# A change to a kernel

A Trainium2 kernel in raw Bass. Each change is traced through the code before it is run; then its result is given, and at the end why.

## The inputs

From the reference program:

~~~python
D_MODEL = 2048
BATCH = 1
SEQ = 512
DEPTH = 2
GRID_W = 64
HEAD_DIM = 128
A_HEADS = 8
A_KV_HEADS = 2
B_HEADS = 4
B_Q_LORA = 512
B_KV_LORA = 256
B_NOPE = 128
B_ROPE = 64
B_V = 128
C_HEADS = 4
WIN_ROWS = 8
WIN_COLS = 16
D_MIX = A_HEADS * HEAD_DIM + B_HEADS * B_V + C_HEADS * HEAD_DIM
Q_BLOCK = 128
ROPE_THETA = 10000.0
NORM_EPS = 1e-6
IN_SPLITS = (
    A_HEADS * HEAD_DIM,
    A_KV_HEADS * HEAD_DIM,
    A_KV_HEADS * HEAD_DIM,
    A_HEADS * HEAD_DIM,
    B_Q_LORA,
    B_KV_LORA,
    B_ROPE,
    B_HEADS * B_V,
    C_HEADS * HEAD_DIM,
    C_HEADS * HEAD_DIM,
    C_HEADS * HEAD_DIM,
    C_HEADS * HEAD_DIM,
)
D_IN = sum(IN_SPLITS)
D_MIX_2 = D_MODEL
EPS = 1e-6
SWA_HEAD_DIM = 64
SWA_HEADS = D_MIX_2 // 2 // SWA_HEAD_DIM
SWA_KV_HEADS = 4
SWA_GROUP = SWA_HEADS // SWA_KV_HEADS
SWA_WIDTH = SWA_HEADS * SWA_HEAD_DIM
SWA_KV_WIDTH = SWA_KV_HEADS * SWA_HEAD_DIM
WINDOW = 128
ROT_DIM = SWA_HEAD_DIM // 4
ROPE_THETA_2 = 500000.0
SG_GROUPS = 8
def setup_inputs(seed=0):
    out = dict(first_inputs(seed))
    for name, value in second_inputs(seed + 1).items():
        if name != "x":
            out[name + "_2"] = value
    return out
def setup_inputs(seed=0):
    import zlib
    import numpy as np
    out = dict(_drawn_inputs(seed))
    spreads = {}
    factors = {'b_mod_2': 4.894,
     'g_post_2': 4.7,
     'swa_sinks_2': 37.338,
     'sg_b_2': 4.845,
     'sg_ln_g_2': 8.0,
     'sg_ln_b_2': 47.18,
     'gla_b_gate_2': 6.691,
     'gla_norm_g_2': 5.774}
    for name, (base, spread) in spreads.items():
        noise = np.random.default_rng([zlib.crc32(name.encode()), seed]).standard_normal(out[name].shape)
        drawn = base * np.exp(spread * noise) if base else spread * noise
        out[name] = __import__('jax').numpy.asarray(drawn.astype(out[name].dtype))
    for name, factor in factors.items():
        out[name] = (out[name] * factor).astype(out[name].dtype)
    return out
~~~

## The kernel

This version passes the check below. Parts that the changes do not touch are left out, as marked.

~~~python
from contextlib import ExitStack
import numpy as np
import concourse.bass as bass
from concourse import mybir
F32 = mybir.dt.float32
F32R = mybir.dt.float32r
I32 = mybir.dt.int32
ALU = mybir.AluOpType
ACT = mybir.ActivationFunctionType
AX = mybir.AxisListType
P = 128
SEQ = 512
TT = SEQ // P
DM = 2048
KC = DM // P
PW = 512
ND = KC // 2
RS, RH = 2, 4
NOUT = DM // PW
NIN, NIN2 = 12, 11
NINS = NIN, NIN2
NP, NP2 = NIN + NOUT, NIN2 + NOUT
# ... lines 23 to 25 left out
B_Q, B_KV, B_NOPE, B_ROPE, B_V = 512, 256, 128, 64, 128
# ... lines 27 to 29 left out
B_CKV_W = B_KV + B_ROPE
# ... lines 31 to 38 left out
MASKED = -1e30
S_H, S_KV, S_D, ROT = 16, 4, 64, 16
S_SC = S_D ** -0.5
# ... lines 42 to 47 stand in the diff
class Count:
    def __init__(self, sem, per, credit=0):
        self.sem, self.per, self.credit = sem, per, credit
        self.made = 0
    def at(self, blk, l, n):
        return l * self.per[blk] + (self.credit + n + (2 * self.per[0] if blk else 0))
# ... lines 54 to 58 left out
def tables():
    t = np.arange(SEQ)
    row, col = t // GRID_W, t % GRID_W
    def axial(width):
        n = width // 2
# ... lines 64 to 71 left out
        return np.ascontiguousarray(out.reshape(2, TT, P, width).transpose(2, 0, 1, 3))
# ... lines 73 to 78 left out
def tables_2():
# ... lines 80 to 89 left out
    for n in range(LEVELS):
        half = CHUNK >> (n + 1)
        m = t // (2 * half) * (2 * half) + half - 1
        sums[:, n, :] = ((u > m) & (u <= t)) | ((u > t) & (u <= m))
        masks[:, n, :] = (u // (2 * half) == t // (2 * half)) & (u // half % 2 == 0) & (t // half % 2 == 1)
# ... lines 95 to 100 left out
def build(nc, io, only_first=False):
    with ExitStack() as ctx:
# ... lines 103 to 106 left out
        sb_at = {}
        def sb(name, shape, dt=F32, at=None):
            size = int(np.prod(shape[1:])) * 4
            offset = place[0] if at is None else at
            t = nc.alloc_sbuf_tensor_at(name, shape, dt, offset=offset, align_bytes=4)
            if at is None:
                sb_at[name] = offset
                place[0] += size
                assert place[0] <= base + arena_bytes, (name, place[0] - base)
            return t
# ... lines 117 to 122 left out
        whi = sb("whi", [P, RH, 2, PW], F32R)
        wlo = sb("wlo", [P, RH, 2, PW], F32R)
        zone_at = place[0]
# ... lines 126 to 132 stand in the diff
        rows = sb("rows", [P, P])
        cols = sb("cols", [P, 96])
        csil = sb("csil", [P, KC])
        ctmp = sb("ctmp", [P, KC])
        ones = sb("ones", [P, 2])
# ... lines 138 to 144 left out
        wmod_at = sb_at["wmod"]
# ... lines 146 to 154 left out
        mv = sb("mv", [P, TT, 2], at=wmod_at + 2304)
        decay = sb("decay", [P, 2, 8], at=wmod_at + 2336)
        es = sb("es", [P, 4], at=wmod_at + 2400)
# ... lines 158 to 163 stand in the diff
            size = int(np.prod(shape))
            names = "abcd"[:len(shape)]
            v = of[:, first:first + size]
            if len(shape) == 1:
                return v
            return v.rearrange(f"p ({' '.join(names)}) -> p {' '.join(names)}",
                               **{n: s for n, s in zip(names, shape)})
        xs = view(0, TT, DM)
# ... lines 172 to 175 left out
        bank = [ctx.enter_context(nc.psum_tensor(f"bank{i}", [P, 512], F32)) for i in range(8)]
        LIN, JOB, OUTB, SCORE, TURN = bank[0:4], bank[0:2], bank[2:4], bank[4:6], bank[6:8]
# ... lines 178 to 180 left out
        MSUM = bank[7]
        rpb_dram = nc.dram_tensor("rpb_pad", (2 * C_H * RPB_R, RPB_P), F32, kind="Internal").ap()
# ... lines 183 to 188 left out
        def count(name, per1, per2=None, credit=0):
            return Count(sem(name), (per1, per1 if per2 is None else per2), credit)
# ... lines 191 to 198 left out
        w_landed = [count(f"w_landed{s}", 16 * NP * ND // RS, 16 * NP2 * ND // RS) for s in range(RS)]
        hi_done = count("hi_done", NP * ND, NP2 * ND)
        lo_done = count("lo_done", NP * ND, NP2 * ND, credit=RS)
        w_used = count("w_used", NP * (ND - 1), NP2 * (ND - 1), credit=RH - 1)
        lin_done = count("lin_done", NP * TT, NP2 * TT, credit=1)
        lin_free = [count(f"lin_free{t}", NP, NP2, credit=1) for t in range(TT)]
        xp_done = count("xp_done", 2 * KC)
        xp_hi = count("xp_hi", 2 * KC)
        xp_free = count("xp_free", 2 * KC, credit=4)
        J1, J2 = 46, 39
        job_done = count("job_done", J1, J2)
        job_ev = count("job_ev", J1, J2, credit=2)
        score_done = count("score_done", UNITS)
        max_done = count("max_done", UNITS)
        exp_done = count("exp_done", UNITS, credit=2)
        turn_done = count("turn_done", UNITS, credit=4)
        pt_done = count("pt_done", UNITS, credit=2)
        pv_done = count("pv_done", UNITS, credit=4)
        fin_done = count("fin_done", UNITS, credit=2)
        sq_done = count("sq_done", TT + TT * NOUT, TT + TT * NOUT)
        tanh_done = count("tanh_done", 16, 16)
        prep = count("prep", 15, 18, credit=TT)
# ... lines 221 to 242 left out
        ajob_ev = count("ajob_ev", 0, 17, credit=2)
# ... lines 244 to 252 left out
        end_in = count("end_in", 16, 16)
        gain_in = count("gain_in", 16, 16 * 3)
        x_saved = count("x_saved", 16 * TT)
# ... lines 256 to 262 stand in the diff
        aside = {}
        def apart(eng):
            if eng not in aside:
                aside[eng] = sem(f"aside{len(aside)}")
            eng.sem_inc(aside[eng], 1)
        block = ctx.enter_context(nc.Block())
        qT_c, kT_c, v_c = view(ZT, C_H, SEQ), view(ZK, C_H, SEQ), view(ZV, TT, PW)
        g_c = view(ZQ, C_H, GM, GRID_W)
        q_a, kv_a = view(ZQ, TT, A_H * HD), view(ZV, TT, 2 * A_KV * HD)
        qT_a, kT_a = view(ZT, 4, SEQ), view(ZK, A_KV, SEQ)
        cq_b, ckv_b = view(ZQ, TT, B_Q), view(ZV, TT, B_CKV_W)
        wuq, wukv = view(PP, 4, 768), view(ZK, 2, 1024)
# ... lines 275 to 294 left out
        BR_C = dict(name="C", first=0, heads=C_H, scores=scores_c, v=lambda h, kt: v_c[:, kt, h * HD:(h + 1) * HD],
                    y=Y_C, j0=1)
        BR_A = dict(name="A", first=16, heads=A_H, scores=scores_a,
                    v=lambda h, kt: kv_a[:, kt, (A_KV + h // 4) * HD:(A_KV + h // 4 + 1) * HD], y=0, j0=9)
        BR_B = dict(name="B", first=48, heads=B_H, scores=scores_b, v=lambda h, kt: v_b[:, kt, h * HD:(h + 1) * HD],
                    y=Y_B, j0=19)
        def turn_job(srcs, width, dst, scale=1.0):
            return ("turn", srcs, width, dst, scale)
# ... lines 303 to 313 left out
        JOBS_B1 = [turn_job([cq_b[:, t, tok(r)] for t in range(TT)], P, cqT[:, r, :], cols[:, B_QC + r:B_QC + r + 1])
# ... lines 315 to 317 left out
                  [turn_job([ckv_b[:, t, B_KV:B_CKV_W] for t in range(TT)], B_ROPE, kpT[0:B_ROPE, :])]
# ... lines 319 to 330 left out
        qT_s, kT_s = view(ZT, 4, SEQ), view(ZK, S_KV, SEQ)
# ... lines 332 to 336 left out
        BR_S = dict(name="S", first=0, heads=S_H, scores=scores_s, y=0, j0=1, blk=1,
# ... lines 338 to 350 left out
        qk_g, vv_g = view(ZV, TT, 2, G_H * G_DK), view(ZK, TT, G_H * G_DV)
# ... lines 352 to 374 left out
        def _(sp):
            def double(blk, l, p, j, w, col, width=PW):
                sp.wait_ge(lo_done.sem, lo_done.at(blk, l, p * ND + j + 1 - RS))
                apart(sp)
# ... lines 379 to 398 stand in the diff
            for t in range(TT):
                sp.dma_start(Y[:, t, :], x_in[:, t, :]).then_inc(boot_x[t], 16)
            sp.wait_ge(boot_pe, 1)
            with sp.Fori(0, 2) as l:
                sp.dma_start(rows[0:KC, :], io["norm_pre"][bass.ds(l, 1), :].rearrange("o (k p) -> (o k) p", p=P))\
                  .then_inc(small_in.sem, 16)
                sp.dma_start(rows[KC:KC + 4, :], io["b_q_norm"][bass.ds(l, 1), :].rearrange("o (k p) -> (o k) p", p=P))\
# ... lines 406 to 412 stand in the diff
                sp.wait_ge(g_built.sem, g_built.at(0, l, 16 * 2 * C_H))
                apart(sp)
# ... lines 415 to 421 stand in the diff
                apart(sp)
                sp.dma_start(view(PP + 3072, 2 * TT * HD), io["rope_a"].rearrange("p a t d -> p (a t d)"))\
                  .then_inc(a_in.sem, 16)
# ... lines 425 to 431 stand in the diff
                apart(sp)
                sp.dma_start(view(PP, 4, 768), io["b_w_uq"][bass.ds(l, 1)].rearrange("o (k p) n -> p (o k) n", p=P))\
                  .then_inc(b_in.sem, 16)
                sp.dma_start(view(ZK, 2, 1024), io["b_w_ukv"][bass.ds(l, 1)].rearrange("o (k p) n -> p (o k) n", p=P))\
# ... lines 436 to 438 left out
                in_panel(l, 10, B_CKV0, B_CKV_W)
                in_panel(l, 11, B_G0)
                out_panel(0, l, NIN, io["w_out"], 0, LEAD)
                sp.wait_ge(fin_done.sem, fin_done.at(0, l, UNITS))
                apart(sp)
                spread(view(ZT, DM), io["norm_post"][bass.ds(l, 1), :], gain_in)
                out_panel(0, l, NIN, io["w_out"], LEAD)
# ... lines 446 to 452 stand in the diff
            sp.wait_ge(mod_added.sem, mod_added.at(0, 2, 0))
            apart(sp)
# ... lines 455 to 460 left out
            def rows_in(first, src):
                n = src.shape[-1] // P
                sp.dma_start(rows[first:first + n, :], src.rearrange("o (k p) -> (o k) p", p=P)).then_inc(small_in.sem, 16)
            with sp.Fori(0, 2) as l:
                one = bass.ds(l, 1)
                sp.wait_ge(job_ev.sem, job_ev.at(1, l, 0))
                apart(sp)
# ... lines 468 to 474 left out
                apart(sp)
# ... lines 476 to 478 left out
                with sp.Fori(0, 3) as p:
                    for j in range(ND):
                        double(1, l, p, j, io["w_in_2"], p * PW)
                with sp.Fori(3, 7) as p:
# ... lines 483 to 487 left out
                apart(sp)
# ... lines 489 to 494 left out
                with sp.Fori(8, 11) as p:
# ... lines 496 to 498 left out
                apart(sp)
                sp.dma_start(gsum, io["gla_sums"]).then_inc(gla_in.sem, 16)
                sp.dma_start(gmasks, io["gla_masks"]).then_inc(gla_in.sem, 16)
                out_panel(1, l, NIN2, io["w_out_2"], 0, LEAD)
                sp.wait_ge(prep.sem, prep.at(1, l, Y_READY + 1))
                apart(sp)
                spread(view(ZT, DM), mod_dram[one, 2 * DM:3 * DM], gain_in)
                spread(view(ZV, DM), io["b_mod_2"][one, 2 * DM:3 * DM], gain_in)
                spread(view(ZK, DM), io["g_post_2"][one, :], gain_in)
                out_panel(1, l, NIN2, io["w_out_2"], LEAD)
                sp.wait_ge(x_saved.sem, x_saved.at(1, l, 16 * TT))
                apart(sp)
                sp.dma_start(xs, x_dram).then_inc(end_in.sem, 16)
                with sp.Fori(NIN2 + 1, NP2) as p:
                    out_panel(1, l, p, io["w_out_2"])
            sp.wait_ge(x_saved.sem, x_saved.at(1, 2, 16 * TT))
            apart(sp)
        @block.tensor
        def _(pe):
            def panel(blk, l, p, width=PW, src=None, n0=0):
                if src is not None:
# ... lines 520 to 525 stand in the diff
                        hi_w, lo_w = whi[:, j % RH, a, 0:width], wlo[:, j % RH, a, 0:width]
                        if src is not None:
                            pe.wait_ge(xp_free.sem, xp_free.at(blk, l, n0 + k + 1))
                            if k + 4 < KC:
                                turns(blk, l, n0, k + 4, src)
                        for t in range(TT):
                            if k == 0:
                                pe.wait_ge(lin_free[t].sem, lin_free[t].at(blk, l, p))
                            out = LIN[t][:, 0:width]
                            hi_x, lo_x = act_hi[:, k, tok(t)], act_lo[:, k, tok(t)]
                            pe.matmul(out, hi_x, lo_w, start=(k == 0), stop=False)
                            pe.matmul(out, hi_x, hi_w, start=False, stop=False)
                            mm = pe.matmul(out, lo_x, hi_w, start=False, stop=(k == KC - 1))
                            if k == KC - 1:
                                mm.then_inc(lin_done.sem, 1)
                    if j < ND - 1:
                        mm.then_inc(w_used.sem, 1)
            def turns(blk, l, n0, k, src):
                if src is xs and k % (KC // 2) == 0:
                    pe.wait_ge(prep.sem, prep.at(blk, l, XS_READY + (2 * k // KC + 1) * TT))
                pe.wait_ge(xp_free.sem, xp_free.at(blk, l, n0 + k + 1 - 4))
                for t in range(TT):
                    tr = pe.transpose(XP[k % 4][:, tok(t)], src[:, t, tok(k)], ident[:, :])
                tr.then_inc(xp_done.sem, 1)
            def job(blk, l, n, jb):
                kind, parts, width, dst, scale = jb
                pe.wait_ge(job_ev.sem, job_ev.at(blk, l, n + 1 - 2))
                apart(pe)
                if kind == "turn":
                    for t, src in enumerate(parts):
                        mm = pe.transpose(JOB[n % 2][0:width, t * src.shape[0]:(t + 1) * src.shape[0]], src,
                                          ident[0:src.shape[0], 0:src.shape[0]])
                else:
                    for r, (lhs, rhs) in enumerate(parts):
                        mm = pe.matmul(JOB[n % 2][0:lhs.shape[-1], 0:width], lhs, rhs, start=(r == 0), stop=(r == len(parts) - 1))
                mm.then_inc(job_done.sem, 1)
            def score(blk, l, br, i):
                u = br["first"] + i
# ... lines 564 to 569 left out
            def turn(blk, l, br, i):
                u = br["first"] + i
# ... lines 572 to 576 left out
            def pv(blk, l, br, i):
                u = br["first"] + i
# ... lines 579 to 585 left out
            def attention(blk, l, br, early=None):
# ... lines 587 to 594 left out
                    if i >= 3:
                        pv(blk, l, br, i - 3)
                pe.wait_ge(fin_done.sem, fin_done.at(blk, l, br["first"] + n))
# ... lines 598 to 607 stand in the diff
            pe.sem_inc(w_used.sem, w_used.credit)
            pe.sem_inc(mod_sum.sem, mod_sum.credit)
            pe.sem_inc(lin_done.sem, lin_done.credit)
            pe.sem_inc(turn_done.sem, turn_done.credit)
            pe.sem_inc(pv_done.sem, pv_done.credit)
# ... lines 613 to 615 left out
            pe.wait_ge(boot_dve, 1)
            with pe.Fori(0, 2) as l:
                pe.wait_ge(small_in.sem, small_in.at(0, l, 48))
# ... lines 619 to 639 stand in the diff
                    job(0, l, j0 + n, jb)
                def next_queries(h):
                    if h + 1 < A_H:
# ... lines 643 to 653 stand in the diff
                    job(0, l, n, jb)
                    n += 1
                pe.wait_ge(b_in.sem, b_in.at(0, l, 48))
# ... lines 657 to 661 left out
                for jb in JOBS_B3:
                    job(0, l, n, jb)
                    n += 1
# ... lines 665 to 673 stand in the diff
                    mm = pe.matmul(OUTB[n % 2][:, c:c + w], lhs, rhs, start=True, stop=True)
                mm.then_inc(ajob_done.sem, 1)
            def decay_sums(l, n, level, pr):
                ajob(l, n, [(gsum[:, level, :], la[:, 2 * pr + i, :], i * 256, 256) for i in range(2)])
            def level_turns(l, g, level, t):
# ... lines 679 to 683 left out
                for w in range(2):
                    for hp in range(2):
                        src = qk_g[:, t, w, tok(hp)] if level == LEVELS else qke[:, s % 2, t % 2, w, tok(hp)]
                        mm = pe.transpose(TURN[g % 2][:, tok(2 * w + hp)], src, ident[:, :])
                mm.then_inc(gt_done.sem, 1)
            def level_scores(l, g):
# ... lines 690 to 694 left out
                for hp in range(2):
                    for e in range(2):
                        half = slice(e * G_DK, (e + 1) * G_DK)
                        mm = pe.matmul(LEVEL[g % 2][e][:, tok(hp)], qkT[half, g % 2, 2 + hp, :], qkT[half, g % 2, hp, :],
                                       start=True, stop=True)
                mm.then_inc(gs_done.sem, 1)
            def gla(l):
# ... lines 702 to 722 left out
                for c in range(7):
                    t, half = c // 2, slice(c % 2 * CHUNK, (c % 2 + 1) * CHUNK)
                    pe.wait_ge(job_ev.sem, job_ev.at(1, l, 32 + c + 1 - 2))
                    apart(pe)
                    for hp in range(2):
                        for e in range(2):
                            h = 2 * hp + e
                            mm = pe.matmul(JOB[c % 2][e * G_DK:(e + 1) * G_DK, tok(hp)],
                                           kt_g[half, t, h * G_DK:(h + 1) * G_DK], vv_g[half, t, tok(h)],
# ... lines 732 to 762 left out
            with pe.Fori(0, 2) as l:
# ... lines 764 to 782 left out
                with pe.Fori(7, 11) as p:
                    panel(1, l, p)
# ... lines 785 to 798 left out
                panel(1, l, NIN2, src=Y, n0=KC)
                apart(pe)
                with pe.Fori(NIN2 + 1, NP2) as p:
                    panel(1, l, p)
        @block.scalar
        def _(act):
            def split_hi(blk, l, p, j, width=PW):
# ... lines 806 to 808 left out
                act.activation(whi[:, j % RH, :, 0:width], stage[:, j % RS, :, 0:width], ACT.Copy)\
                   .then_inc(hi_done.sem, 1)
            def panel(blk, l, p, take, width=PW, after=True, next_width=PW, between=None, turned=None):
                if turned:
                    for k in range(2 * LEAD):
                        turned(k)
                for j in range(LEAD, ND):
                    split_hi(blk, l, p, j, width)
                    if turned:
                        turned(2 * j)
                        turned(2 * j + 1)
                    if between:
                        between(j)
                if after:
                    for j in range(LEAD):
                        split_hi(blk, l, p + 1, j, next_width)
                if take:
                    take(l, p)
            def take_copy(dst, width=PW, blk=0):
                def go(l, p):
                    for t in (0, 2):
                        act.wait_ge(lin_done.sem, lin_done.at(blk, l, p * TT + t + 1))
                        act.activation(dst(t, p), LIN[t][:, 0:width], ACT.Copy).then_inc(lin_free[t].sem, 1)
                return go
            def take_tanh(blk=0):
                def go(l, p):
                    for t in range(TT):
# ... lines 836 to 838 left out
                        act.activation(tanh_tmp[:, t % 2, :], LIN[t][:, :], ACT.Tanh, scale=0.5)\
                           .then_inc(tanh_done.sem, 1)
                return go
            def mod_row_out(l, p):
                act.wait_ge(mod_sum.sem, mod_sum.at(0, l, p + 1))
                act.wait_ge(mod_row.sem, mod_row.at(0, l, 16 * p))
                act.activation(mrow[:, :], MSUM[0:1, :], ACT.Copy).then_inc(mod_ev.sem, 1)
                act.wait_ge(mod_ev.sem, mod_ev.at(0, l, p + 1))
# ... lines 847 to 853 stand in the diff
                    if blk == 0:
                        act.wait_ge(boot_x[t], 16)
                    act.dma_start(x_dram[:, t, :], Y[:, t, :]).then_inc(x_saved.sem, 16)
                    act.activation(xs[:, t, :], Y[:, t, :], ACT.Square, accum_out=ss[:, t:t + 1])\
# ... lines 858 to 871 left out
            def exp(blk, l, br, i):
                u = br["first"] + i
                act.wait_ge(max_done.sem, max_done.at(blk, l, u + 1))
                act.wait_ge(turn_done.sem, turn_done.at(blk, l, u + 1 - 4))
                kw = dict(bias=nmx[:, u % 4, 1:2])
                if br["name"] == "A":
                    kw["scale"] = rsq[:, i % 4, i // 4:i // 4 + 1]
                elif br["name"] != "B":
                    kw["scale"] = -1.0
                w = P * len(tiles_of(br, i))
                act.activation(probs[:, u % 4, 0:w], SCORE[u % 2][:, 0:w], ACT.Exp, accum_out=sm[:, u % 4:u % 4 + 1], **kw)\
# ... lines 883 to 886 left out
            def take_turn(blk, l, br, i):
                u = br["first"] + i
# ... lines 889 to 899 left out
            def out_panel(blk, l, p, after, turned=None):
                panel(blk, l, p, None, after=after, turned=turned)
# ... lines 902 to 908 stand in the diff
            act.sem_inc(ajob_ev.sem, ajob_ev.credit)
            act.sem_inc(mod_row.sem, mod_row.credit)
            act.sem_inc(pt_done.sem, pt_done.credit)
            act.wait_ge(boot_pe, 1)
            act.activation(ctmp[:, :], JOB[0][:, 0:KC], ACT.Tanh, scale=0.5).then_inc(boot_act, 1)
            with act.Fori(0, 2) as l:
# ... lines 915 to 918 left out
                in_panel(l, 0, take_copy(lambda t, p: view(0, TT, PW)[:, t, :]), turned=turned_hi(0, l, 0, cols))
                in_panel(l, 1, take_copy(lambda t, p: view(2048, TT, PW)[:, t, :]))
# ... lines 921 to 930 stand in the diff
                in_panel(l, 10, take_copy(lambda t, p: ckv_b[:, t, :], B_CKV_W), width=B_CKV_W)
# ... lines 932 to 940 stand in the diff
                    if j == 5:
                        act.wait_ge(angles_done.sem, angles_done.at(1, l, 1))
# ... lines 943 to 945 left out
            def gelu_between(l):
                def go(j):
# ... lines 948 to 954 left out
                    if j % 2 == 0:
                        act.activation(gelu_tmp, x.rearrange("p t n -> p (t n)"), ACT.Square).then_inc(gelu_act.sem, 1)
# ... lines 957 to 988 left out
            with act.Fori(0, 2) as l:
# ... lines 990 to 993 left out
                panel(1, l, 0, take_copy(lambda t, p: q_s[:, t, 0:PW], blk=1), turned=turned_mod(l))
                panel(1, l, 1, take_copy(lambda t, p: q_s[:, t, PW:2 * PW], blk=1), between=sines(l))
                panel(1, l, 2, take_copy(lambda t, p: kv_s[:, t, :], blk=1))
                with act.Fori(3, 7) as p:
                    panel(1, l, p, take_tanh(1))
                act.wait_ge(sink_in.sem, sink_in.at(1, l, 16))
                attention(1, l, BR_S)
                with act.Fori(7, 9) as p:
                    panel(1, l, p, take_copy(lambda t, p: zone[:, bass.ds(ZQ + (p - 7) * 2048 + t * PW, PW)], blk=1))
                panel(1, l, 9, take_copy(lambda t, p: view(ZV, TT, PW)[:, t, :], blk=1), between=gelu_between(l))
# ... lines 1004 to 1017 left out
        def _(dve):
            def split_lo(blk, l, p, j, width=PW):
# ... lines 1020 to 1023 left out
                dve.tensor_tensor(wlo[:, j % RH, :, 0:width], stage[:, j % RS, :, 0:width],
                                  whi[:, j % RH, :, 0:width].bitcast(F32), ALU.subtract).then_inc(lo_done.sem, 1)
            def panel(blk, l, p, take, width=PW, after=True, next_width=PW, between=None, turned=None):
                if turned:
                    for k in range(2 * LEAD):
                        turned(k)
                for j in range(LEAD, ND):
                    split_lo(blk, l, p, j, width)
                    if turned:
                        turned(2 * j)
                        turned(2 * j + 1)
                    if between:
                        between(j)
                if after:
                    for j in range(LEAD):
                        split_lo(blk, l, p + 1, j, next_width)
                if take:
                    take(l, p)
            def take_copy(dst, width=PW, blk=0):
                def go(l, p):
                    for t in (1, 3):
                        dve.wait_ge(lin_done.sem, lin_done.at(blk, l, p * TT + t + 1))
                        dve.tensor_copy(dst(t, p), LIN[t][:, 0:width]).then_inc(lin_free[t].sem, 1)
# ... lines 1047 to 1055 left out
            def rsqrt(blk, l, n, width):
                v, y, a = (nv[:, i, 0:n] for i in range(3))
                dve.wait_ge(dve_link.sem, dve_link.now(blk, l))
                dve.tensor_scalar(v, ss[:, 0:n], 1.0 / width, EPS, ALU.mult, ALU.add).then_inc(dve_link.next(), 1)
# ... lines 1060 to 1062 left out
                dve.tensor_scalar(y.bitcast(I32), a.bitcast(I32), -1, 0x5F3759DF, ALU.mult, ALU.add).then_inc(dve_link.next(), 1)
                for i in range(3):
# ... lines 1065 to 1070 left out
                    dve.scalar_tensor_tensor(out=out, in0=a, scalar=1.5, in1=y, op0=ALU.add, op1=ALU.mult).then_inc(dve_link.next(), 1)
# ... lines 1072 to 1096 left out
            def take_job(blk, l, n, jb):
                kind, parts, width, dst, scale = jb
                dve.wait_ge(job_done.sem, job_done.at(blk, l, n + 1))
                if kind == "turn":
                    src = JOB[n % 2][0:width, 0:sum(s.shape[0] for s in parts)]
                else:
                    src = JOB[n % 2][:, 0:width]
                if isinstance(scale, float) and scale == 1.0:
                    dve.tensor_copy(dst, src).then_inc(job_ev.sem, 1)
                else:
                    dve.tensor_scalar(dst, src, scale, None, ALU.mult).then_inc(job_ev.sem, 1)
            def row_max(blk, l, br, i):
# ... lines 1109 to 1112 left out
                if br["name"] == "C":
                    bias = g_c[:, h, 6 - 2 * t:14 - 2 * t, :].rearrange("p m k -> p (m k)")
                    apart(dve)
                    dve.tensor_tensor_reduce(s, s, bias, 1.0, 3.0e38, ALU.add, ALU.min, nm).then_inc(max_done.sem, 1)
# ... lines 1117 to 1120 left out
                elif br["name"] == "S":
                    w = P * len(tiles_of(br, i))
                    apart(dve)
                    dve.tensor_tensor_reduce(s[:, 0:w], s[:, 0:w], band[:, 2 * P - w:2 * P], 1.0, sinks[:, h:h + 1],
                                             ALU.add, ALU.min, nm).then_inc(max_done.sem, 1)
                else:
                    dve.tensor_reduce(nm, s, AX.X, ALU.max, negate=True).then_inc(max_done.sem, 1)
            def finish(blk, l, br, i):
# ... lines 1129 to 1132 left out
                if br["name"] == "S":
                    total = den[:, u % 4:u % 4 + 1]
                    dve.tensor_tensor(total, sm[:, u % 4:u % 4 + 1], es[:, u % 4:u % 4 + 1], ALU.add).then_inc(dve_link.next(), 1)
# ... lines 1136 to 1150 left out
            def out_panel(blk, l, p, after, between=None, turned=None):
                panel(blk, l, p, None, after=after, between=between, turned=turned)
                for t in range(TT):
                    dve.wait_ge(sq_done.sem, sq_done.at(blk, l, TT + (p - NINS[blk]) * TT + t + 1))
                    dve.tensor_tensor(Y[:, t, bass.ds((p - NINS[blk]) * PW, PW)], LIN[t][:, :],
                                      zone[:, bass.ds(ZT + (p - NINS[blk]) * PW, PW)], ALU.mult).then_inc(lin_free[t].sem, 1)
            def residual(blk, l):
                dve.tensor_reduce(ss[:, 0:TT], ss[:, TT:TT + TT * NOUT].rearrange("p (t q) -> p t q", t=TT), AX.X, ALU.add).then_inc(dve_link.next(), 1)
                rsqrt(blk, l, TT, DM)
                dve.wait_ge(end_in.sem, end_in.at(blk, l, 16))
                for t in range(TT):
                    dve.scalar_tensor_tensor(out=Y[:, t, :], in0=Y[:, t, :], scalar=rs[:, t:t + 1], in1=xs[:, t, :],
                                             op0=ALU.mult, op1=ALU.add).then_inc(prep.sem, 1)
# ... lines 1164 to 1175 left out
            def a_sums(l, t):
# ... lines 1177 to 1186 left out
                dve.tensor_reduce(ss[:, t * nh:(t + 1) * nh], sq, AX.X, ALU.add).then_inc(dve_link.next(), 1)
# ... lines 1188 to 1223 left out
            def b_between(l):
                junk = view(ZT + 1024, PW)
                def go(j):
                    if j == 2:
                        for t in range(TT):
                            dve.wait_ge(lin_free[t].sem, lin_free[t].at(0, l, 11))
                        for t in range(TT):
                            for x, o in ((cq_b[:, t, :], 0), (ckv_b[:, t, 0:B_KV], TT)):
                                dve.tensor_tensor_reduce(junk[:, 0:x.shape[-1]], x, x, float(B_Q // x.shape[-1]), 0.0,
                                                         ALU.mult, ALU.add, ss[:, o + t:o + t + 1]).then_inc(dve_link.next(), 1)
# ... lines 1234 to 1247 left out
            dve.sem_inc(lo_done.sem, lo_done.credit)
            for c in lin_free:
                dve.sem_inc(c.sem, c.credit)
            for c in (xp_free, job_ev, fin_done, prep):
                dve.sem_inc(c.sem, c.credit)
            dve.wait_ge(boot_act, 1)
            dve.scalar_tensor_tensor(out=csil[:, :], in0=ctmp[:, :], scalar=1.0, in1=JOB[0][:, 0:KC],
                                     op0=ALU.add, op1=ALU.mult).then_inc(boot_dve, 1)
# ... lines 1256 to 1323 left out
            def angles(l):
# ... lines 1325 to 1327 left out
                def go(j):
# ... lines 1329 to 1351 left out
                    dve.tensor_scalar(cosine, prod, -1.0, np.pi / 2, ALU.mult, ALU.add).then_inc(angles_done.sem, 1)
                return go
            def swa_rope(l):
# ... lines 1355 to 1360 left out
                for x, n, o in ((q_s, S_H, 0), (kv_s[:, :, 0:S_KV * S_D], S_KV, 2048)):
# ... lines 1362 to 1371 left out
                    if n == S_H:
                        dve.tensor_tensor(x2, t3, t4, ALU.add).then_inc(dve_link.next(), 1)
                dve.wait_ge(dve_link.sem, dve_link.now(1, l))
                dve.tensor_tensor(x2, t3, t4, ALU.add).then_inc(prep.sem, 1)
            def gelu_between(l):
                def go(j):
# ... lines 1378 to 1384 left out
                    if j % 2 == 0:
                        dve.tensor_scalar(gelu_tmp, gelu_tmp, GELU_A, 1.0, ALU.mult, ALU.add).then_inc(dve_link.next(), 1)
# ... lines 1387 to 1425 left out
            def spatial(l):
# ... lines 1427 to 1432 left out
                for n in range(4):
                    dve.wait_ge(job_done.sem, job_done.at(1, l, 23 + n + 1))
                    for i in range(2):
                        g = 2 * n + i
                        tmp = view(PP + (n % 2) * PW + i * 256, TT, SG_C)
                        src = JOB[(23 + n) % 2][:, i * 256:(i + 1) * 256].rearrange("p (t c) -> p t c", t=TT)
# ... lines 1439 to 1450 left out
            def gla(l):
                dve.wait_ge(job_done.sem, job_done.at(1, l, 28))
                dve.tensor_copy(cgT[0:G_RANK, :], JOB[1][0:G_RANK, :]).then_inc(job_ev.sem, 1)
                for pr in range(2):
                    dve.wait_ge(job_done.sem, job_done.at(1, l, 28 + pr + 1))
                    dve.tensor_tensor(lg[:, pr * 512:(pr + 1) * 512].rearrange("p (t n) -> p t n", t=2),
                                      JOB[pr % 2][:, :].rearrange("p (t n) -> p t n", t=2),
                                      over(gate_b, 2), ALU.add).then_inc(job_ev.sem, 1)
# ... lines 1459 to 1528 left out
                for t in range(TT):
# ... lines 1530 to 1533 left out
                    for e in range(2):
                        half = og[:, t, :, :].rearrange("p (h e) v -> p h e v", e=2)[:, :, e, :]
# ... lines 1536 to 1544 left out
                    dve.tensor_reduce(ss[:, t * G_H:(t + 1) * G_H], osq, AX.X, ALU.add).then_inc(dve_link.next(), 1)
# ... lines 1546 to 1555 left out
            with dve.Fori(0, 2) as l:
# ... lines 1557 to 1560 left out
                dve.tensor_tensor(cols[:, 32:48], cols[:, 32:48], cols[:, 64:80], ALU.add).then_inc(dve_link.next(), 1)
                dve.tensor_tensor(cols[:, 16:32], cols[:, 16:32], cols[:, 48:64], ALU.add).then_inc(dve_link.next(), 1)
                dve.tensor_scalar(bias_c[:, :], cols[:, 80:88], 0.5, None, ALU.mult).then_inc(dve_link.next(), 1)
                dve.wait_ge(dve_link.sem, dve_link.now(1, l))
                dve.scalar_tensor_tensor(out=cols[:, 0:16], in0=cols[:, 32:48], scalar=1.0, in1=cols[:, 0:16],
                                         op0=ALU.add, op1=ALU.mult).then_inc(dve_link.next(), 1)
# ... lines 1567 to 1569 left out
                panel(1, l, 0, take_copy(lambda t, p: q_s[:, t, 0:PW], blk=1), turned=turned_mod(l))
                panel(1, l, 1, take_copy(lambda t, p: q_s[:, t, PW:2 * PW], blk=1), between=angles(l))
                panel(1, l, 2, take_copy(lambda t, p: kv_s[:, t, :], blk=1))
                dve.wait_ge(x_saved.sem, x_saved.at(1, l, 16 * TT))
                panel(1, l, 3, take_gate(lambda p: 0, lambda p: 0, 1), between=lambda j: swa_rope(l) if j == 4 else None)
                with dve.Fori(4, 7) as p:
                    panel(1, l, p, take_gate(lambda p: (p - 3) * PW, lambda p: p - 3, 1))
# ... lines 1577 to 1586 left out
                with dve.Fori(7, 9) as p:
                    panel(1, l, p, take_copy(lambda t, p: zone[:, bass.ds(ZQ + (p - 7) * 2048 + t * PW, PW)], blk=1))
                panel(1, l, 9, take_copy(lambda t, p: view(ZV, TT, PW)[:, t, :], blk=1), between=gelu_between(l))
                panel(1, l, 10, take_copy(lambda t, p: vv_g[:, t, :], blk=1), between=norm_between(l))
# ... lines 1591 to 1595 left out
                def gains(j):
                    if j == ND - 1:
                        g = view(ZT, DM)
                        dve.wait_ge(gain_in.sem, gain_in.at(1, l, 48))
                        dve.tensor_tensor(g, g, view(ZV, DM), ALU.add).then_inc(dve_link.next(), 1)
                        dve.wait_ge(dve_link.sem, dve_link.now(1, l))
                        dve.tensor_tensor(g, g, view(ZK, DM), ALU.mult).then_inc(dve_link.next(), 1)
                        dve.wait_ge(dve_link.sem, dve_link.now(1, l))
                out_panel(1, l, NIN2, True, gains, turned=turned_lo(1, l, KC, 0.5))
                with dve.Fori(NIN2 + 1, NP2 - 1) as p:
                    out_panel(1, l, p, True)
                out_panel(1, l, NP2 - 1, False)
# ... lines 1608 to 1610 left out
        def _(pool):
            pool.sem_inc(mod_used.sem, mod_used.credit)
            pool.memset(ident[:, :], 0.0).then_inc(boot_pool, 1)
            pool.memset(ones[:, :], 1.0).then_inc(boot_pool, 1)
            pool.memset(view(ZV, RPB_P + 1), 0.0).then_inc(boot_pool, 4)
            pool.wait_ge(boot_pool, 6)
            pool.affine_select(out=ident[:, :], in_=ident[:, :], compare_op=ALU.not_equal, fill=1.0,
                               base=0, pattern=[[-1, P]], channel_multiplier=1).then_inc(boot_pool, 1)
# ... lines 1619 to 1639 stand in the diff
                    for rr in range(2):
                        src = bass.AP(tensor=rpb_dram.tensor,
                                      offset=((l * C_H + h) * RPB_R + 1 - rr) * RPB_P + GRID_W - 1,
                                      ap=[[RPB_P, GM], [-1, GRID_W], [1, GRID_W]])
                        pool.dma_start(g_dram[l, rr * GRID_W:(rr + 1) * GRID_W, h].rearrange("c m k -> m c k"), src)\
                            .then_inc(g_built.sem, 16)
# ... lines 1646 to 1659 stand in the diff
                    if level == 0:
                        continue
                    n = pr * 12 + (level - 1) * 2 + i
# ... lines 1663 to 1666 left out
                    pool.tensor_tensor(acc, acc, stmp[:, g % 2, :, :], ALU.add).then_inc(ga_done.sem, 1)
INPUTS = ["x", "norm_pre", "norm_post", "w_in", "a_q_norm", "a_k_norm", "b_q_norm", "b_kv_norm", "b_w_uq", "b_w_ukv",
          "c_rpb", "w_out", "c_2", "positions_2", "w_mod_2", "b_mod_2", "g_pre_2", "g_post_2", "w_in_2", "w_out_2",
# ... lines 1670 to 1680 left out
    io = {name: nc.dram_tensor(f"in_{name}", a.shape, mybir.dt.from_np(a.dtype), kind="ExternalInput").ap()
          for name, a in arrays.items()}
# ... lines 1683 to 1686 left out
~~~

## The check

Each version is built for the chip and then run in the instruction-level simulator with its race detector on. The run must end, and the outputs must be finite and agree with the reference within bounds. A version can fail by a data race, a semaphore race, a deadlock, NaN or inf, wrong values, a read of memory that it has not written, or a refusal by the build. The simulator fills memory that was never written with NaN and refuses most reads of bytes that still belong to an earlier tile.

## Change 1, to the kernel above

~~~diff
--- before.py
+++ after.py
@@ -42,6 +42,8 @@
 SG_G, SG_C = 8, 64
 G_H, G_DK, G_DV, G_RANK, CHUNK = 4, 64, 128, 16, 64
 LEVELS = 6
+MOD_STEPS = (2, 2, 2, 1, 2, 2, 2, 1)
+MOD_AT = {2: 0, 3: 1, 4: 2, 5: 3, 7: 4, 8: 5, 9: 6, 10: 7, 11: 8, 13: 9, 14: 10, 15: 11}
 CUM, TAIL = LEVELS, LEVELS + 1
 SU0, CG0, Z0 = 1536, 3584, 3600
 GELU_A, GELU_B = 0.044715, 0.7978845608028654
@@ -126,7 +128,7 @@
         zone = sb("zone", [P, 14336])
         wmod = sb("wmod", [P, 2, PW])
         mprod = sb("mprod", [P, PW])
-        macc = sb("macc", [P, PW])
+        macc = sb("macc", [P, 2, PW])
         mrow = sb("mrow", [1, PW])
         ident = sb("ident", [P, P])
         gmask = sb("gmask", [P, GRID_W])
@@ -158,6 +160,7 @@
         cgw = sb("cgw", [P, KC, G_RANK], at=wmod_at + 2432)
         cgw_hi = sb("cgw_hi", [P, KC, G_RANK], F32R, at=sb_at["mprod"])
         cgw_lo = sb("cgw_lo", [P, KC, G_RANK], F32R, at=sb_at["mprod"] + 4 * KC * G_RANK)
+        junk = sb("junk", [P, PW], at=sb_at["macc"])
         den = sb("den", [P, 4], at=wmod_at + 2416)
         PP, ZQ, ZT, ZK, ZV = 0, 4096, 8192, 10240, 12288
         def view(first, *shape, of=zone):
@@ -256,7 +259,7 @@
         mod_landed = [count(f"mod_landed{s}", 16 * NIN * KC // 2, 0) for s in range(2)]
         mod_used = count("mod_used", NIN * KC, 0, credit=2)
         mod_added = count("mod_added", NIN * KC, 0)
-        mod_sum = count("mod_sum", NIN, 0, credit=1)
+        mod_sum = count("mod_sum", NIN, 0, credit=2)
         mod_ev = count("mod_ev", NIN, 0, credit=1)
         mod_row = count("mod_row", 16 * NIN, 0, credit=1)
         dve_link = count("dve_link", DVE_LINKS1, DVE_LINKS2)
@@ -379,20 +382,24 @@
                 src = w[bass.ds(l, 1), 2 * j * P:(2 * j + 2) * P, bass.ds(col, width)]
                 sp.dma_start(stage[:, j % RS, :, 0:width], src.rearrange("o (a p) n -> p (o a) n", p=P))\
                   .then_inc(w_landed[j % RS].sem, 16)
-            def mod_double(l, p, j):
-                for k in (2 * j, 2 * j + 1):
-                    sp.wait_ge(mod_used.sem, mod_used.at(0, l, p * KC + k + 1 - 2))
+            def mod_tiles(l, p, j):
+                first = p * sum(MOD_STEPS) + sum(MOD_STEPS[0:j])
+                for m in range(first, min(first + MOD_STEPS[j], NIN * KC)):
+                    q, k = m // KC, m % KC
+                    sp.wait_ge(mod_used.sem, mod_used.at(0, l, m + 1 - 2))
                     apart(sp)
-                    src = io["w_mod_2"][bass.ds(l, 1), k * P:(k + 1) * P, bass.ds(p * PW, PW)]
+                    src = io["w_mod_2"][bass.ds(l, 1), k * P:(k + 1) * P, q * PW:(q + 1) * PW]
                     sp.dma_start(wmod[:, k % 2, :], src.rearrange("o p n -> (o p) n"))\
                       .then_inc(mod_landed[k % 2].sem, 16)
             def in_panel(l, p, col, width=PW):
                 for j in range(ND):
                     double(0, l, p, j, io["w_in"], col, width)
-                    mod_double(l, p, j)
+                    mod_tiles(l, p, j)
             def out_panel(blk, l, p, w, first=0, last=ND):
                 for j in range(first, last):
                     double(blk, l, p, j, w, (p - NINS[blk]) * PW)
+                    if blk == 0:
+                        mod_tiles(l, p, j)
             def spread(dst, src, landed):
                 sp.dma_start(dst, src.broadcast_to([P, src.shape[-1]])).then_inc(landed.sem, 16)
             sp.dma_start(rows[0:KC, :], io["c_2"].rearrange("o (k p) -> (o k) p", p=P)).then_inc(boot_dma, 16)
@@ -406,7 +413,7 @@
                   .then_inc(small_in.sem, 16)
                 sp.dma_start(rows[KC + 4:KC + 6, :], io["b_kv_norm"][bass.ds(l, 1), :].rearrange("o (k p) -> (o k) p", p=P))\
                   .then_inc(small_in.sem, 16)
-                with sp.Fori(0, 2) as p:
+                for p in range(2):
                     in_panel(l, p, C_Q0 + p * PW)
                 sp.wait_ge(xp_done.sem, xp_done.at(0, l, KC))
                 apart(sp)
@@ -415,7 +422,7 @@
                 sp.dma_start(gmask[:, :], io["near_mask"]).then_inc(g_in.sem, 16)
                 sp.dma_start(view(ZQ, C_H * GM * GRID_W),
                              g_dram[bass.ds(l, 1)].rearrange("o p h m k -> (o p) (h m k)")).then_inc(g_in.sem, 16)
-                with sp.Fori(2, 4) as p:
+                for p in range(2, 4):
                     in_panel(l, p, C_Q0 + p * PW)
                 in_panel(l, 4, 0)
                 sp.wait_ge(fin_done.sem, fin_done.at(0, l, 16))
@@ -425,7 +432,7 @@
                 for n, name in enumerate(("a_q_norm", "a_k_norm")):
                     src = io[name][bass.ds(l, 1), :]
                     sp.dma_start(view(PP + 2560 + n * HD, HD), src.broadcast_to([P, HD])).then_inc(a_in.sem, 16)
-                with sp.Fori(5, 9) as p:
+                for p in range(5, 9):
                     in_panel(l, p, (p - 4) * PW)
                 in_panel(l, 9, B_CQ0)
                 sp.wait_ge(fin_done.sem, fin_done.at(0, l, 48))
@@ -446,7 +453,7 @@
                 sp.wait_ge(x_saved.sem, x_saved.at(0, l, 16 * TT))
                 apart(sp)
                 sp.dma_start(xs, x_dram).then_inc(end_in.sem, 16)
-                with sp.Fori(NIN + 1, NP) as p:
+                for p in range(NIN + 1, NP):
                     out_panel(0, l, p, io["w_out"])
             sp.wait_ge(mod_row.sem, mod_row.at(0, 2, 0))
             apart(sp)
@@ -520,6 +527,8 @@
                     for k in range(4):
                         turns(blk, l, n0, k, src)
                 for j in range(ND):
+                    if blk == 0 and j == 2 and p in MOD_AT:
+                        mod_row_sum(l, MOD_AT[p])
                     pe.wait_ge(lo_done.sem, lo_done.at(blk, l, p * ND + j + 1))
                     for a in range(2):
                         k = 2 * j + a
@@ -598,10 +607,7 @@
             def mod_row_sum(l, p):
                 pe.wait_ge(mod_added.sem, mod_added.at(0, l, (p + 1) * KC))
                 pe.wait_ge(mod_ev.sem, mod_ev.at(0, l, p))
-                pe.matmul(MSUM[0:1, :], ones[:, 0:1], macc[:, :], start=True, stop=True).then_inc(mod_sum.sem, 1)
-            def in_panel(l, p, width=PW, **kw):
-                panel(0, l, p, width, **kw)
-                mod_row_sum(l, p)
+                pe.matmul(MSUM[0:1, :], ones[:, 0:1], macc[:, p % 2, :], start=True, stop=True).then_inc(mod_sum.sem, 1)
             def banks_free(l, panels, blk=0):
                 for t in range(TT):
                     pe.wait_ge(lin_free[t].sem, lin_free[t].at(blk, l, panels))
@@ -619,21 +625,20 @@
                 pe.wait_ge(lin_free[0].sem, lin_free[0].at(0, l, 0))
                 job(0, l, 0, turn_job([rows[0:KC + 6, :]], P, None))
                 pe.wait_ge(job_ev.sem, job_ev.at(0, l, 1))
-                in_panel(l, 0, src=xs)
-                apart(pe)
-                with pe.Fori(1, 4) as p:
-                    in_panel(l, p)
+                pe.wait_ge(mod_ev.sem, mod_ev.at(0, l, 0))
+                panel(0, l, 0, src=xs)
+                for p in range(1, 4):
+                    panel(0, l, p)
                 banks_free(l, 4)
-                pe.wait_ge(mod_ev.sem, mod_ev.at(0, l, 4))
+                pe.wait_ge(mod_ev.sem, mod_ev.at(0, l, 2))
                 for n, jb in enumerate(JOBS_C):
                     job(0, l, BR_C["j0"] + n, jb)
                 pe.wait_ge(job_ev.sem, job_ev.at(0, l, BR_C["j0"] + 8))
                 attention(0, l, BR_C)
-                apart(pe)
-                with pe.Fori(4, 9) as p:
-                    in_panel(l, p)
+                for p in range(4, 9):
+                    panel(0, l, p)
                 banks_free(l, 9)
-                pe.wait_ge(mod_ev.sem, mod_ev.at(0, l, 9))
+                pe.wait_ge(mod_ev.sem, mod_ev.at(0, l, 6))
                 pe.wait_ge(prep.sem, prep.at(0, l, A_READY + 1))
                 j0 = BR_A["j0"]
                 for n, jb in enumerate(JOBS_AK + JOBS_AQ[0:1]):
@@ -643,11 +648,11 @@
                         job(0, l, j0 + 3 + h, JOBS_AQ[h + 1])
                     pe.wait_ge(job_ev.sem, job_ev.at(0, l, j0 + 3 + h))
                 attention(0, l, BR_A, next_queries)
-                in_panel(l, 9)
-                in_panel(l, 10, B_CKV_W)
-                in_panel(l, 11)
+                panel(0, l, 9)
+                panel(0, l, 10, B_CKV_W)
+                panel(0, l, 11)
                 banks_free(l, NIN)
-                pe.wait_ge(mod_ev.sem, mod_ev.at(0, l, NIN))
+                pe.wait_ge(mod_ev.sem, mod_ev.at(0, l, 9))
                 pe.wait_ge(prep.sem, prep.at(0, l, BTM_READY + 1))
                 n = BR_B["j0"]
                 for jb in JOBS_B1:
@@ -665,9 +670,9 @@
                 pe.wait_ge(job_ev.sem, job_ev.at(0, l, n))
                 attention(0, l, BR_B)
                 panel(0, l, NIN, src=Y, n0=KC)
-                apart(pe)
-                with pe.Fori(NIN + 1, NP) as p:
+                for p in range(NIN + 1, NP):
                     panel(0, l, p)
+            pe.wait_ge(mod_ev.sem, mod_ev.at(0, 2, 0))
             def ajob(l, n, parts):
                 pe.wait_ge(ajob_ev.sem, ajob_ev.at(1, l, n + 1 - 2))
                 for lhs, rhs, c, w in parts:
@@ -847,7 +852,8 @@
                 act.dma_start(mod_dram[bass.ds(l, 1), bass.ds(p * PW, PW)], mrow[:, :]).then_inc(mod_row.sem, 16)
             def in_panel(l, p, take, **kw):
                 panel(0, l, p, take, **kw)
-                mod_row_out(l, p)
+                if p in MOD_AT:
+                    mod_row_out(l, MOD_AT[p])
             def square_sums(blk, l):
                 for t in range(TT):
                     act.wait_ge(prep.sem, prep.at(blk, l, t + 1 - TT))
@@ -902,7 +908,8 @@
                 for t in range(TT):
                     act.wait_ge(sq_done.sem, sq_done.at(blk, l, TT + (p - NINS[blk]) * TT + t - 1))
                     act.wait_ge(lin_done.sem, lin_done.at(blk, l, p * TT + t + 1))
-                    act.activation((mprod, macc)[t % 2][:, :], LIN[t][:, :], ACT.Square,
+                    spare = view(ZK + t % 2 * PW, PW) if blk == 0 else (mprod, junk)[t % 2][:, :]
+                    act.activation(spare, LIN[t][:, :], ACT.Square,
                                    accum_out=ss[:, bass.ds(TT + t * NOUT + p - NINS[blk], 1)]).then_inc(sq_done.sem, 1)
             act.sem_inc(exp_done.sem, exp_done.credit)
             act.sem_inc(mod_ev.sem, mod_ev.credit)
@@ -921,10 +928,10 @@
                 in_panel(l, 2, take_copy(lambda t, p: v_c[:, t, :]))
                 in_panel(l, 3, take_tanh())
                 attention(0, l, BR_C)
-                with act.Fori(4, 6) as p:
+                for p in range(4, 6):
                     in_panel(l, p, take_copy(lambda t, p: zone[:, bass.ds(ZQ + t * 1024 + (p - 4) * PW, PW)]))
                 in_panel(l, 6, take_copy(lambda t, p: kv_a[:, t, :]))
-                with act.Fori(7, 9) as p:
+                for p in range(7, 9):
                     in_panel(l, p, take_tanh())
                 attention(0, l, BR_A)
                 in_panel(l, 9, take_copy(lambda t, p: cq_b[:, t, :]), next_width=B_CKV_W)
@@ -932,9 +939,9 @@
                 in_panel(l, 11, take_tanh())
                 attention(0, l, BR_B)
                 out_panel(0, l, NIN, True, turned=turned_hi(0, l, KC, 0.5))
-                with act.Fori(NIN + 1, NP - 1) as p:
-                    out_panel(0, l, p, True)
-                out_panel(0, l, NP - 1, False)
+                for p in range(NIN + 1, NP):
+                    out_panel(0, l, p, p < NP - 1)
+                    mod_row_out(l, MOD_AT[p])
             act.wait_ge(mod_row.sem, mod_row.at(0, 2, 0))
             def sines(l):
                 def go(j):
@@ -1619,21 +1626,21 @@
             pool.dma_start(rpb_pad[0:2 * C_H * RPB_R, 48:48 + RPB_C],
                            io["c_rpb"].rearrange("l h r c -> (l h r) c")).then_inc(boot_rpb, 16)
             pool.wait_ge(boot_dve, 2)
-            def mod_panel(l, p):
+            def mod_panel(l, p, ring):
                 for k in range(KC):
                     m = p * KC + k
                     pool.wait_ge(mod_landed[k % 2].sem, mod_landed[k % 2].at(0, l, 16 * (p * (KC // 2) + k // 2 + 1)))
                     if k == 0:
-                        pool.wait_ge(mod_sum.sem, mod_sum.at(0, l, p))
+                        pool.wait_ge(mod_sum.sem, mod_sum.at(0, l, p - 1))
                     apart(pool)
                     pool.tensor_scalar(mprod[:, :], wmod[:, k % 2, :], csil[:, k:k + 1], 0.0, ALU.mult, ALU.add)\
                         .then_inc(mod_used.sem, 1)
                     pool.wait_ge(mod_used.sem, mod_used.at(0, l, m + 1))
                     apart(pool)
                     if k == 0:
-                        pool.tensor_copy(macc[:, :], mprod[:, :]).then_inc(mod_added.sem, 1)
+                        pool.tensor_copy(macc[:, ring, :], mprod[:, :]).then_inc(mod_added.sem, 1)
                     else:
-                        pool.tensor_tensor(macc[:, :], macc[:, :], mprod[:, :], ALU.add).then_inc(mod_added.sem, 1)
+                        pool.tensor_tensor(macc[:, ring, :], macc[:, ring, :], mprod[:, :], ALU.add).then_inc(mod_added.sem, 1)
                     pool.wait_ge(mod_added.sem, mod_added.at(0, l, m + 1))
             def bias_tiles(l):
                 for h in range(C_H):
@@ -1646,14 +1653,16 @@
             for l in range(2):
                 pool.wait_ge(prep.sem, prep.at(0, l, 0))
                 apart(pool)
-                mod_panel(l, 0)
+                mod_panel(l, 0, 0)
                 if l == 0:
                     pool.wait_ge(boot_rpb, 16)
                     pool.dma_start(rpb_dram, rpb_pad[0:2 * C_H * RPB_R, :]).then_inc(boot_rpb, 16)
                     pool.wait_ge(boot_rpb, 32)
                 bias_tiles(l)
-                with pool.Fori(1, NIN) as p:
-                    mod_panel(l, p)
+                mod_panel(l, 1, 1)
+                with pool.Fori(1, NIN // 2) as half:
+                    for ring in range(2):
+                        mod_panel(l, 2 * half + ring, ring)
             with pool.Fori(0, 2) as l:
                 for g in range(4 * (LEVELS + 1)):
                     pr, level, i = g // (2 * LEVELS + 2), g // 2 % (LEVELS + 1), g % 2
~~~

### Trace

1. Hunks in order.
 - Constants: `MOD_STEPS` (2,2,2,1,2,2,2,1), and `MOD_AT`, a map from panel to mod row.
 - `macc` grows from [P, PW] to [P, 2, PW], 2048 more bytes per partition.
 - New `junk` alias over `macc` half 0.
 - `mod_sum` credit goes from 1 to 2.
 - SP: `mod_double` becomes `mod_tiles`, which also runs in block 0's `out_panel`. It touches `wmod`, `mod_used` and `mod_landed`. SP `Fori` loops become Python loops.
 - PE: `mod_row_sum` moves inside `panel` at `j == 2`. It touches `macc`, MSUM (bank 7), `mod_added`, `mod_ev` and `mod_sum`. The `mod_ev` waits change to 0, 2, 6 and 9, and one is added after the loop.
 - ACT: `mod_row_out` runs only for panels in `MOD_AT` and in the out panels. The Square's spare output goes to ZK in block 0.
 - Pool: `mod_panel` takes `ring` and waits for `mod_sum` at `p - 1`. Rows run 0, 1, then pairs 2..11.

2. Tile coverage. `sum(MOD_STEPS)` = 14. Panel p starts at tile 14p: panel 0 covers 0..13, panel 6 covers 84..97, panel 7 covers 98..111, panel 12 covers 168..181, panel 13 covers 182..191 (capped by `NIN * KC` = 192). Panels 14 and 15 give empty ranges. All 192 tiles are issued once, in order. Panel 12 is split at LEAD over two calls and still visits each j once.

3. Are enough tiles issued before each row sum? Row q needs 16(q+1) tiles, and whole panels before P issue 14P.
 - q=0, P=2: 28 ≥ 16. q=1, P=3: 42 ≥ 32. q=2, P=4: 56 ≥ 48. q=3, P=5: 70 ≥ 64.
 - q=4, P=7: 98 ≥ 80. q=8, P=11: 154 ≥ 144. q=9, P=13: 182 ≥ 160. q=11, P=15: 192 ≥ 192.
 The supply side closes. The opposite direction, SP running too far ahead of the sums, needs its own check.

4. Ring wait in Pool: `pool.wait_ge(mod_sum.sem, mod_sum.at(0, l, p - 1))`. At l=0 the threshold is 2 + p - 1 = p + 1, and the semaphore holds 2 + sums. Row p therefore needs p - 1 sums, that is rows 0..p-2. Row 2 needs sum 0, which frees ring half 0. At l=1, row 0 needs 12 + 2 - 1 = 13, so 11 sums, which includes row 10, the last user of half 0. The ring is safe against overwriting. For row 6 the threshold is 7, so the sums of rows 0..4 must exist.

5. SP's wait: `sp.wait_ge(mod_used.sem, mod_used.at(0, l, m + 1 - 2))`. The semaphore holds 2 + used, so tile m needs used ≥ m - 1. With sum q missing, Pool may consume rows 0..q+1, which is 16(q+2) tiles, and SP may issue tiles up to 16(q+2) + 1, a total of 16(q+2) + 2.

6. How far must SP get for PE to reach sum q? In PE's `panel` the row sum stands under `j == 2`, after steps j=0 and j=1. Each of those runs `pe.wait_ge(lo_done.sem, lo_done.at(blk, l, p * ND + j + 1))`. Step j=1 of panel P needs weight double (P,1). In SP's `in_panel` the order is `double(0, l, p, j, ...)` then `mod_tiles(l, p, j)`, so double (P,1) is issued after the tiles of (P,0), at 14P + 2 tiles. The condition is 16(q+2) + 2 ≥ 14P + 2.
 - q=0, P=2: 34 against 30, holds.
 - q=1, P=3: 50 against 44, holds.
 - q=2, P=4: 66 against 58, holds.
 - q=3, P=5: 82 against 72, holds.
 - q=4, P=7: 98 against 100, does not hold.

7. That case by hand, l=0. Sums 0..3 were made in panels 2, 3, 4 and 5; panel 6 has no entry in `MOD_AT`. `mod_sum` = 6. Pool finishes row 5 (needs 6), so used = 96 and `mod_used` = 98. Row 6 waits for `mod_sum` ≥ 7 and stops before its first `tensor_scalar`. SP issues tile 97 at panel 6, j=7 (threshold 2 + 96 = 98, met). It then issues double (7,0) and reaches tile 98, whose threshold is 2 + 97 = 99. The semaphore stays at 98 until tile 96, the first of row 6, is multiplied.

8. Can sum 4 be made without SP? It sits in PE panel 7 at j=2. PE must first pass j=1, where `lo_done` must count split (7,1). DVE's `split_lo` for (7,1) reads `stage[:, 1]`, which must hold double (7,1). The wait lines inside `split_lo` and `split_hi` are left out, but `w_landed` is the count SP increments for each double, and (7,1) has not been issued. A split that did not wait for it would be reading the wrong data. DVE splitting early by LEAD does not help, since the load itself is missing. The cycle is SP tile 98 → Pool tile 96 → PE sum 4 → DVE/ACT split (7,1) → SP double (7,1). Nothing printed breaks it, and no other line increments `mod_sum` in the loop.

9. Does timing matter? Every threshold above is a fixed count and SP's queue has one order, so a slower or faster engine does not change it. The former code used `Fori` with one row per panel and the sum after the panel, so it does not settle this case.

10. Remaining rows: q=5, P=8: 114 against 114, holds. q=6, P=9: 130 against 128, holds. q=7, P=10: 146 against 142, holds. q=8, P=11: 162 against 156, holds. q=9, P=13: 178 against 184, fails too. Tile 178 is panel 12, j=5, and needs tile 176 of row 11, which needs sum 9 in panel 13. So a second cycle would stand behind the first.

11. Is anything earlier faulty? Bank 7 is MSUM and TURN[1]. Before attention C, PE waits `mod_ev.at(0, l, 2)`, and sums 0 and 1 are the only ones issued by panel 3, so ACT has copied both out. The sum in panel 3 waits for one eviction, which ACT does at the end of its panel 2, before splits beyond LEAD of panel 3; PE at j=2 needs only splits 0 and 1. Closed.

12. ACT's `mod_sum.at(0, l, p + 1)` gives 3 for row 0 with credit 2, so one real sum. This matches `pe.sem_inc(mod_sum.sem, mod_sum.credit)`. `ones` and both halves of `macc` are written by Pool before use: k=0 is a copy into `macc[:, ring, :]`. No unwritten read.

13. Space: `macc` adds 2048 bytes. The arena size is left out, so the total cannot be formed. `junk` (2048 bytes) fits in `macc`'s first half and is used only in block 1. The Square outputs in ZK come after panel 11, beyond the stop.

14. Weighing: the cycle in steps 7 and 8 is certain on every schedule at layer 0, panel 7, before the altered out panels. The second cycle in step 10 is met later. No race was found before it. The forecast is a hang.

Verdict before the run: it deadlocks (chance of passing: 4 in 100).

### Result

The version deadlocked.

~~~text
DeadlockException: Deadlock detected!
simulate(): machine quiescent with 40 timeline(s) still parked — deadlock:
  core 0 I-12992: parked on SemWait { wait: SyncWait { sync_type: semaphore, id: 112, ant_name: Some("w_landed1"), wait_mode: sem_ge_reg, wait_value: None, wait_reg: Some("Activation_tmp_12983") }, receive_overhead_ns: 4 }
  core 0 I-1550: parked on SemWait { wait: SyncWait { sync_type: semaphore, id: 169, ant_name: Some("mod_used"), wait_mode: sem_ge_reg, wait_value: None, wait_reg: Some("SP_tmp_1547") }, receive_overhead_ns: 0 }
  core 0 I-16873: parked on SemWait { wait: SyncWait { sync_type: semaphore, id: 113, ant_name: Some("hi_done"), wait_mode: sem_ge_reg, wait_value: None, wait_reg: Some("DVE_tmp_16869") }, receive_overhead_ns: 11 }
  core 0 I-22193: parked on SemWait { wait: SyncWait { sync_type: semaphore, id: 171, ant_name: Some("mod_sum"), wait_mode: sem_ge_reg, wait_value: None, wait_reg: Some("Pool_tmp_22190") }, receive_overhead_ns: 8 }
  core 0 I-5837: parked on SemWait { wait: SyncWait { sync_type: semaphore, id: 117, ant_name: Some("lin_free0"), wait_mode: sem_ge_reg, wait_value: None, wait_reg: Some("PE_tmp_5834") }, receive_overhead_ns: 29 }
[cut]
~~~

## Trying a fix

Steps 7, 8 and 10 found it. SP waits on `mod_used`, Pool on `mod_sum`, ACT on `w_landed1`, DVE on `hi_done`; PE waits on `lin_free0`, likely entering panel 7. The message is cut. Thirteen tiles per panel keep SP within the ring in panels 7 and 13; `MOD_AT` can stay.

~~~diff
--- before.py
+++ after.py
@@ -43,5 +43,5 @@
 G_H, G_DK, G_DV, G_RANK, CHUNK = 4, 64, 128, 16, 64
 LEVELS = 6
-MOD_STEPS = (2, 2, 2, 1, 2, 2, 2, 1)
+MOD_STEPS = (2, 2, 2, 1, 2, 1, 2, 1)
 MOD_AT = {2: 0, 3: 1, 4: 2, 5: 3, 7: 4, 8: 5, 9: 6, 10: 7, 11: 8, 13: 9, 14: 10, 15: 11}
 CUM, TAIL = LEVELS, LEVELS + 1
~~~

Double (P,1) now follows 13P + 2 tiles: 93 against 98 at panel 7 and 171 against 178 at 13. The other rows also fit. Supply is tightest for row 8: 143 tiles before panel 11, and step (11,0) brings 145 against 144. Panel 14 reaches 192 before the last sum. The unrun out panels, where Square writes into ZK, and the second layer might still hide a race, but the counts close. Chance of passing: 80 in 100.

The patched version passed the check.

The run confirms that the counts close at all printed waits, and that neither the Square output in ZK nor layer 1 hid another fault under this check; no chip ran it. The patch cures the cycle and adds no wait. Step j = 5 now carries one tile, so the last tiles move from panel 13 to panel 14. `MOD_AT`, with ACT's `mod_row_out` calls and any `mod_ev` count that a moved row changes, is another place to mend.

## Why change 1 failed

The rule is arithmetic in the code: with sum q missing, SP may issue 16(q + 2) + 2 tiles, and the double that PE or an early split needs must come within them. Before the change each panel carried its own row: double (p,7) followed 16p + 14 tiles against 16(p + 1) + 2 allowed without sum p, so the sum after panel p was always reachable.

The semaphore cycle is fixed by counts, so a chip would hang too (not run).

The trace in hindsight. The forecast was right. Steps 5 to 8 decided it, and their numbers recount correctly. Step 8 stops PE at the split of (7,1); PE in fact parks earlier, at the start of panel 7, likely because ACT's early splits stand before its `take` of panel 6. `LEAD` is left out, so that order rests on its value, but the cycle is the same. Step 10's second cycle was not reached by the failing run. The patched version lowers the tiles per panel, which closes both on paper; the run shows only that the two together pass. The arena total of step 13 stayed unformed, but the build reached simulation.

To carry over. When a producer's loads are interleaved on one queue with the loads that let its consumer advance, compare, for every consumer position, the loads the queue must issue first with the most that the ring and credits allow before that consumer acts.
